# A change to a kernel

A Trainium2 kernel in raw Bass. Each change is traced through the code before it is run; then its result is given, and at the end why.

## The inputs

From the reference program:

~~~python
D_MODEL = 1024
BATCH = 1
SEQ = 256
DEPTH = 1
CHUNK = 64
N_META = 16
META_PAD = (CHUNK - N_META % CHUNK) % CHUNK
RMS_EPS = 1e-6
GLA_HEADS = 4
GLA_DK = D_MODEL // 8
GLA_DV = D_MODEL // 4
GLA_GATE_RANK = 16
GLA_GATE_NORM = 16.0
GLA_QK = GLA_HEADS * GLA_DK
GLA_VW = GLA_HEADS * GLA_DV
SSD_D_INNER = 2 * D_MODEL
SSD_HEADDIM = 64
SSD_HEADS = SSD_D_INNER // SSD_HEADDIM
SSD_GROUPS = 4
SSD_HPG = SSD_HEADS // SSD_GROUPS
SSD_STATE = 128
SSD_CONV = 4
SSD_BC = SSD_GROUPS * SSD_STATE
SSD_XBC = SSD_D_INNER + 2 * SSD_BC
PEER_HEADS = 8
PEER_N_KEYS = 128
PEER_N_EXPERTS = PEER_N_KEYS * PEER_N_KEYS
PEER_KEY_DIM = 256
PEER_HALF = PEER_KEY_DIM // 2
PEER_TOPK = 16
PEER_BLOCK = 256
IN_SPLITS = (GLA_QK, GLA_QK, GLA_VW, GLA_VW, GLA_GATE_RANK, SSD_D_INNER, SSD_XBC, SSD_HEADS, D_MODEL, D_MODEL)
IN_WIDTH = GLA_QK * 2 + GLA_VW * 2 + GLA_GATE_RANK + SSD_D_INNER + SSD_XBC + SSD_HEADS + 2 * D_MODEL
DEPTH_2 = 2
N_A_LAYERS = DEPTH_2 // 2
RET_HEADS = 4
def setup_inputs(seed=0):
    out = dict(first_inputs(seed))
    for name, value in second_inputs(seed + 1).items():
        if name != "x":
            out[name + "_2"] = value
    return out
def setup_inputs(seed=0):
    import zlib
    import numpy as np
    out = dict(_drawn_inputs(seed))
    spreads = {}
    factors = {'ret_norm_post_2': 3.301, 'kv_norm_2': 4.5, 'sb_norm_pre_2': 4.268, 'sb_norm_post_2': 4.96}
    for name, (base, spread) in spreads.items():
        noise = np.random.default_rng([zlib.crc32(name.encode()), seed]).standard_normal(out[name].shape)
        drawn = base * np.exp(spread * noise) if base else spread * noise
        out[name] = __import__('jax').numpy.asarray(drawn.astype(out[name].dtype))
    for name, factor in factors.items():
        out[name] = (out[name] * factor).astype(out[name].dtype)
    return out
~~~

## The kernel

This version passes the check below. Parts that the changes do not touch are left out, as marked.

~~~python
import math
from contextlib import ExitStack
import numpy as np
import concourse.bass as bass
from concourse import mybir
F32 = mybir.dt.float32
F32R = mybir.dt.float32r
U32 = mybir.dt.uint32
ALU = mybir.AluOpType
ACT = mybir.ActivationFunctionType
AX = mybir.AxisListType
D = 1024
NM = 16
TX = 256
T = NM + TX
NTOP = 16
EPS = 1e-6
CH = 1024
NR = 4
NS = 5
# ... lines 21 to 27 stand in the diff
NPAR = P_GATE2 + 512
B_FFN, B_FIN, B_RPOST, B_SPOST, B_D = 0, 1024, 2048, 3072, 4096
C_ID, C_SCAN, C_AHEAD, C_IOTA = 0, 128, 128 + 4 * T, 384 + 4 * T
NC1 = C_IOTA + 16
E_COS, E_SIN, E_RET, E_NTRI, E_NONE, E_STRICT, E_LIM = 0, 256, 512, 2048, 2176, 2304, 2432
NC2 = 2560
class Engine:
    def __init__(self, sem, chained):
        self.sem, self.chained = sem, chained
# ... lines 37 to 39 left out
    def __call__(self, make, *after, signal=True, chain=None):
        after = list(after)
        if (self.chained if chain is None else chain) and self.n:
            after.append((self.sem, self.n))
# ... lines 44 to 49 left out
        self.program.append((waits, make, signal))
# ... lines 51 to 63 left out
def flat(points):
    out = []
    for p in points:
        if p is None:
# ... lines 68 to 70 left out
        if isinstance(p, tuple) and len(p) == 2 and not isinstance(p[0], (tuple, list)) and isinstance(p[1], int):
            out.append(p)
# ... lines 73 to 76 left out
def gates_and_xs():
    at = [8240, 5136]
    out = []
    for which in GATES_XS:
        out.append(("T", "w_in", at[which], 1, 1024))
# ... lines 82 to 100 left out
def chunk_plan():
    chunks = []
    for kind, name, c0, n, k in tile_order():
        width, rows = (128, 1024) if kind == "T" else (512, 256)
        group = 4 if kind == "T" and k > 1024 else 1
        chunks += [(kind, name, c0 + width * (g + i), kk, k) for g in range(0, n, group) for kk in range(k // rows)
                   for i in range(group)]
    return chunks
PEER_END = next(n for n, c in enumerate(chunk_plan()) if c[1] == "ret_w_in_2")
def build(nc, stream, par, rows, con1, con2, xin, meta, subk, peer_uv, out, stage=99, debug=None):
    chunks = chunk_plan()
    ctx = ExitStack()
    with ctx:
# ... lines 114 to 118 left out
        SLAB = sb("SLAB", [128, 2 * NS * CH + 2 * XW])
        slab_at = nc.sbuf_base - 4 * (2 * NS * CH + 2 * XW)
        def in_slab(name, at, n):
            return nc.alloc_sbuf_tensor_at(name, [128, n], F32R, offset=slab_at + 4 * at)
        whi = [in_slab(f"whi{i}", CH * i, CH) for i in range(NS)]
        wlo = [in_slab(f"wlo{i}", CH * (NS + i), CH) for i in range(NS)]
        XH = in_slab("XH", 2 * NS * CH, XW)
        XL = in_slab("XL", 2 * NS * CH + XW, XW)
# ... lines 127 to 131 left out
        ps = [ctx.enter_context(nc.psum_tensor(f"ps{i}", [128, 512], F32)) for i in range(8)]
        scr = nc.dram_tensor("scr", [2, 32, 128], F32).ap()
        PE = Engine(sem("s_pe"), False)
        A = Engine(sem("s_act"), True)
# ... lines 136 to 139 left out
        ident = C1[:, C_ID:C_ID + 128]
        def par_(c, n=1):
            return PAR[:, c:c + n]
        places = {}
        def place(name, at, n):
            assert at + n <= ARENA, name
            places[name] = (at, n)
            return AR[:, at:at + n]
# ... lines 148 to 154 left out
        loaded, split, used = {}, {}, {}
        state = {"load": 0, "split": 0, "next": 0, "limit": PEER_END, "fence": None, "hold": None}
        def load(i):
            if i < len(chunks) and i == state["load"]:
                state["load"] += 1
                loaded[i] = dma(SP, raw[i % NR][:, :], stream[i], s_raw[i % NR], split.get(i - NR), state["hold"])
        def do_split(i):
            if i < min(len(chunks), state["limit"]) and i == state["split"]:
                state["split"] += 1
                r, h, l = raw[i % NR][:, :], whi[i % NS], wlo[i % NS]
                free = (used.get(i - NS), state["fence"])
                a = A(lambda e: e.activation(h[:, :], r, ACT.Copy), loaded[i], free, chain=False)
                b = V(lambda e: e.tensor_tensor(l[:, :], r, h[:, :].bitcast(F32), ALU.subtract), a, loaded[i], free,
                      chain=False)
                split[i] = (a, b)
                load(i + NR)
        def next_chunk(kind):
            i = state["next"]
            assert chunks[i][0] == kind, (i, chunks[i], kind)
            state["next"] = i + 1
            for n in range(state["split"], i + AHEAD + 1):
                do_split(n)
            return i
        bank_free = {i: None for i in range(8)}
        ring = {"at": 0, "steps": 1, "banks": (0, 1, 2, 3)}
        def stream_bank():
            ring["at"] += 1
            return ring["banks"][ring["at"] % len(ring["banks"])]
        sides, mid = [], []
        def side_step(every=1):
            if sides and ring["steps"] >= every:
                try:
                    next(sides[0])
                except StopIteration:
                    sides.pop(0)
        def side_all():
            while sides:
                side_step()
        def triple(out_ap, st_h, st_l, mv_h, mv_l, first, last, sig, *after):
            pairs = [(st_h, mv_h), (st_h, mv_l), (st_l, mv_h)]
            for n, (s, m) in enumerate(pairs):
# ... lines 196 to 202 left out
        def stream_T(consumers, x_off, stride, x_ready):
            kt = chunks[state["next"]][4] // 128
            group = 4 if kt > 8 else 1
            for c0 in range(0, len(consumers), group):
                banks = [stream_bank() for _ in range(group)]
                for kk in range(kt // 8):
                    for b, (t0, n, use) in zip(banks, consumers[c0:c0 + group]):
                        o = ps[b][:, 0:n]
                        i = next_chunk("T")
                        for k in range(8):
# ... lines 213 to 216 left out
                            tok = triple(o, whi[i % NS][:, ws], wlo[i % NS][:, ws], XH[:, xs], XL[:, xs], kg == 0, kg == kt - 1,
                                         k == 7, split[i], at_k(x_ready, kg), bank_free[b])
                            if k == 3:
                                while mid:
# ... lines 221 to 226 left out
        def stream_N(blocks, ktiles, x_off, stride, t0, x_ready, use, xh=XH, xl=XL, pick=None):
            for blk in range(blocks):
                banks = [stream_bank(), stream_bank()]
                for kk in range(ktiles // 2):
                    j = next_chunk("N")
                    for tt in range(2):
                        o = ps[banks[tt]][:, :]
                        for k in range(2):
# ... lines 235 to 238 left out
                            hi, lo = (xh[:, xs], xl[:, xs]) if pick is None else pick(kg, tt)
                            tok = triple(o, hi, lo, whi[j % NS][:, ws], wlo[j % NS][:, ws], kg == 0,
                                         kg == ktiles - 1, k == 1, split[j], at_k(x_ready, kg), bank_free[banks[tt]])
                        if kk == ktiles // 2 - 1:
                            bank_free[banks[tt]] = use(blk, tt, o, tok)
# ... lines 244 to 248 left out
        def mm(out_ap, l, r, start, stop, sig, *after, onto=False):
            return PE(lambda e: e.matmul(out_ap, l, r, start=start, stop=stop, skip_group_check=onto), *after, signal=sig)
        def tr(out_ap, in_ap, sig, *after):
            return PE(lambda e: e.transpose(out_ap, in_ap, ident), *after, signal=sig)
        def split_to(at, src, gain, *after, xh=XH, xl=XL):
            if gain is None:
                a = A(lambda e: e.activation(at(xh), src, ACT.Copy), *after)
                return V(lambda e: e.tensor_tensor(at(xl), src, at(xh).bitcast(F32), ALU.subtract), a, *after)
            a = A(lambda e: e.activation(at(xh), src, ACT.Copy, scale=gain), *after)
            return V(lambda e: e.scalar_tensor_tensor(at(xl), src, gain, at(xh).bitcast(F32), ALU.mult, ALU.subtract), a, *after)
        def diagonals(dst, scale, *after):
            V(lambda e: e.tensor_scalar(dst[:, 0, :], ident, scale[:, 0:1], None, ALU.mult), *after)
            return V(lambda e: e.tensor_scalar(dst[:, 1, :], ident, scale[:, 1:2], None, ALU.mult))
        def turned(b, at, src, f, diag, *after):
            mm(ps[b][:, at:at + 128], src[:, 0, f], diag[:, 0, :], True, True, False, *after)
            return mm(ps[b][:, at + 128:at + 256], src[:, 1, f], diag[:, 1, :], True, True, True)
# ... lines 265 to 296 left out
        for c in range(5):
# ... lines 298 to 305 left out
            if c in (2, 4):
                do_split(c // 2 - 1)
            if c:
                for k in (2 * c - 2, 2 * c - 1):
# ... lines 310 to 314 left out
                    x_ready[k] = bank_free[b] = split_to(lambda X, k=k: X[:, k * T:k * T + T], ps[b][:, 0:T], par_(P_LNMIX + k),
# ... lines 316 to 340 left out
        pts = {}
        def cons_small(o, tok):
            pts["small"] = A(lambda e: e.copy(SMT[:, :], o), tok)
            return pts["small"]
        def cons_k(h):
            def use(o, tok):
                pts[f"k{h}"] = A(lambda e: e.copy(kT[:, h, :], o), tok)
                if h == 3:
                    sides.append(gates_side())
# ... lines 350 to 356 left out
        def cons_v(f):
            def use(o, tok):
                pts[f"v{f}"] = A(lambda e: e.copy(vT[:, f, :], o), tok)
                return pts[f"v{f}"]
            return use
        def gates_side():
            for h in range(4):
                b = 4 + h % 4
                tok = mm(ps[b][:, 0:T], PAR[32:48, P_GATE2 + h * 128:P_GATE2 + h * 128 + 128], SMT[32:48, :], True, True, True,
                         pts["small"], bank_free[b], c_ready)
                bank_free[b] = V(lambda e, h=h, b=b: e.tensor_scalar(GX[:, h, :], ps[b][:, 0:T], par_(P_BGATE + h), None,
# ... lines 368 to 395 left out
            W = slice(0, 32)
            dx, de, dn, ds_, dq, dp = (dts[W, j, :] for j in range(6))
# ... lines 398 to 446 left out
        def gla_side():
# ... lines 448 to 483 left out
            X = slice(16, T)
            V(lambda e: e.tensor_tensor(chunked(qS[:, :, :], 0), chunked(qT[:, :, :], 0), chunked(GX[:, :, X], 0), ALU.mult), qs,
              pts["eG"], last)
            V(lambda e: e.tensor_tensor(qE1[:, :, :, :], chunked(qT[:, :, :], 1), chunked(GX[:, :, X], 1), ALU.mult))
            yield
            V(lambda e: e.tensor_tensor(kEn[:, :, :], kT[:, :, X], GE[:, :, X], ALU.mult), pts["eGn"])
            yield
            V(lambda e: e.tensor_tensor(qEn[:, :, :], qT[:, :, :], GE[:, :, X], ALU.mult), qs)
            yield
            prod = V(lambda e: e.tensor_tensor(kE[:, :, :], kT[:, :, X], GX[:, :, X], ALU.mult))
            yield
            prod = V(lambda e: e.tensor_tensor(chunked(qS[:, :, :], 1), qE1[:, :, :, :],
                                               chunked(GX[:, :, X], 0)[:, :, :, 63:64].broadcast_to([128, 4, 2, 64]), ALU.mult))
# ... lines 497 to 499 left out
            def features(i, v):
                for g in range(2):
# ... lines 502 to 506 left out
                    bank_free[b] = pts["ox"] = split_to(
                        lambda X, g=g, i=i: X[:, 8 * T:].rearrange("p (j g t) -> p j g t", g=2, t=TX)[:, :, g, 128 * i:128 * i + 128],
                        ps[b][:, :].rearrange("p (j t) -> p j t", j=4), par_(P_GLAN + g), tok)
# ... lines 510 to 512 left out
            def attention(i):
                c0, c1 = slice(128 * i, 128 * i + 64), slice(128 * i + 64, 128 * i + 128)
                for h in range(4):
                    a, z = slice(128 * h, 128 * h + 64), slice(128 * h + 64, 128 * h + 128)
                    w = slice(64 * h, 64 * h + 64)
                    mm(ps[4][L, a], kEn[:, h, c0], qS[:, h, c0], True, True, False, prod, bank_free[4], bank_free[7])
                    mm(ps[4][R, z], kEn[:, h, c1], qE1[:, h, i, :], True, True, False)
                    mm(ps[7][L, w], kE[:, h, c0], qEn[:, h, c0], True, True, False)
                    mm(ps[7][R, w], kE[:, h, c1], qEn[:, h, c1], True, True, False)
                    tok = mm(ps[4][L, z], KC[:, h, i, :], qE1[:, h, i, :], True, True, h == 3)
                at = attS[:, i, :, :]
                full, part = (ps[b][:, 0:n].rearrange("p (h t) -> p h t", h=4) for b, n in ((4, 512), (7, 256)))
                mask = C1[:, C_AHEAD:C_AHEAD + 256].bitcast(U32).rearrange("p (h t) -> p h t", h=4)
                A(lambda e: e.copy(at[L, :, :], full[L, :, :]), tok, att_zero)
                a = bank_free[4] = A(lambda e: e.copy(at[R, :, 64:128], full[R, :, 64:128]))
                V(lambda e: e.copy_predicated(at[L, :, 0:64], mask[L, :, :], part[L, :, :]), a)
                return V(lambda e: e.copy_predicated(at[R, :, 64:128], mask[R, :, :], part[R, :, :]))
            for i in range(2):
# ... lines 531 to 535 left out
                for h in range(4):
                    o = ps[5 + h // 2][:, (h % 2) * 256:(h % 2) * 256 + 256]
                    mm(o, qS[:, h, 128 * i:128 * i + 128], SGLA[:, h, :], True, False, False, pts["SGLA"], bank_free[5], bank_free[6])
                    otok = mm(o, attS[:, i, h, :], vN[:, i, h * 256:h * 256 + 256], False, True, h == 3, v)
# ... lines 540 to 559 left out
        stream_T([(0, T, cons_small)] + [(0, T, cons_k(h)) for h in range(4)] + [(NM, TX, cons_q(h)) for h in range(4)]
                 + [(0, T, cons_v(f)) for f in range(8)], 0, T, x_ready)
        def use_g(blk, tt, o, tok):
            pts[f"sg{tt}"] = a = A(lambda e: e.activation(SG[:, tt, blk * 512:blk * 512 + 512], o, ACT.Silu), tok)
            return a
        stream_N(2, 8, 0, T, NM, x_ready, use_g)
        sides.append(gla_side())
# ... lines 567 to 588 left out
        def silu():
            while late:
                f, dst, v = late.pop()
                pts[f"c{f}"] = A(lambda e: e.activation(dst, dst, ACT.Silu), v)
        def conv(f, dst, first_free):
            def use(o, tok):
                p = f % 2
                a = A(lambda e: e.copy(XP[:, p, 3:3 + T], o), tok, xp_free[p], v0)
                w = P_CONVW + 4 * f
                a = d = A(lambda e: e.activation(dst, o, ACT.Identity, bias=par_(P_CONVB + f), scale=par_(w + 3)), first_free())
                for j in range(3):
                    v = V(lambda e, j=j: e.scalar_tensor_tensor(dst, XP[:, p, j:j + T], par_(w + j), dst, ALU.mult, ALU.add), d)
                xp_free[p] = v
                silu()
                late.append((f, dst, v))
# ... lines 604 to 611 left out
        def until(*keys):
            while any(k not in pts for k in keys):
                assert sides, keys
                side_step()
        def decays(g):
# ... lines 617 to 620 left out
            for i in range(2):
                cols = slice(16 + 128 * i, 144 + 128 * i)
                tok = mm(ps[7][:, 128 * i:128 * i + 128], BT[:, g, cols], CT[:, g, cols], True, True, i == 1, bank_free[7],
# ... lines 624 to 626 left out
            A(lambda e: e.copy(cbm[0:64, :, :], two[0:64, :, :]), tok, cbm_zero, pts.get(f"M{g - 2}"))
            cb = bank_free[7] = A(lambda e: e.copy(cbm[64:128, :, 64:128], two[64:128, :, 64:128]))
# ... lines 629 to 644 left out
        def first_side():
            nonlocal cbm_zero
            cbm_zero = V(lambda e: e.memset(CBM[:, :, :, :], 0.0), pts["ox"])
            for n, (i, c0) in enumerate(((2, 0), (0, 16), (1, 144))):
# ... lines 649 to 651 left out
                pts["bn"] = bank_free[b] = A(lambda e, i=i, b=b: e.copy(BN[:, i, :], ps[b][:, :]), tok, pts["ox"])
                yield
            yield from decays(0)
        def ssd_side(g):
# ... lines 656 to 683 left out
            tok = mm(ps[6][:, :], BN[0:16, 2, 128 * g:128 * g + 128], XE[0:16, 1, :], True, True, True, xe[2], bank_free[6], pts["bn"])
            s_ready = bank_free[6] = A(lambda e: e.copy(SS[:, :], ps[6][:, :]), tok, pts.get("pe_ssd"))
# ... lines 686 to 690 left out
            for i in range(2):
                cols = slice(16 + 128 * i, 144 + 128 * i)
                tok = mm(ps[5][:, :], CT[:, g, cols], SS[:, :], True, True, True, s_ready, bank_free[5])
                if i == 0:
                    u = mm(ps[6][:, :], BN[:, 0, 128 * g:128 * g + 128], XE[:, 0, :], True, True, True, bank_free[6], xe[0])
# ... lines 696 to 707 left out
                for r in range(8):
                    tok = mm(ps[4][:, 64 * r:64 * r + 64], Mg[:, i, r, :], XD[:, i, 64 * r:64 * r + 64], True, True, r == 7,
# ... lines 710 to 725 left out
        ring["steps"] = 2
# ... lines 727 to 730 left out
        sides.append(first_side())
        def conv_x(f):
            inner = conv(f, XSG[:, (f // 4) % 2, f % 4, :], lambda: pts[f"xsg{f // 4 - 2}"] if f >= 8 else pts["KD"])
            def use(o, tok):
# ... lines 735 to 737 left out
                if f % 4 == 3:
                    sides.append(ssd_side(f // 4))
                return r
            return use
        gates = [(NM, TX, cons_gate(GA[:, f, :], f"ga{f}")) for f in range(8)] + [(NM, TX, cons_gate(GB[:, f, :], f"gb{f}")) for f in range(8)]
# ... lines 743 to 753 left out
        stream_T([(0, TX, cons_ya(f)) for f in range(8)], 8 * T, TX, pts["ox"])
        def use_z(blk, tt, o, tok):
            zs = ZS[:, tt, :]
            a = A(lambda e: e.activation(zs, o, ACT.Silu), tok, pts.get(f"zs{tt}"))
            until(f"y{blk}{tt}")
            yg = Y[:, tt, 512 * blk:512 * blk + 512]
            c = 16 + 2 * blk + tt
            pts[f"zs{tt}"] = v = V(lambda e: e.tensor_tensor(yg, yg, zs, ALU.mult), a)
            q = A(lambda e: e.activation(zs, yg, ACT.Square, accum_out=SM[:, c:c + 1]), v)
            pts[f"zs{tt}"] = pts[f"zq{blk}{tt}"] = q
            if tt and blk < 3:
                sides.append(y_side(blk))
            return a
        y_at = [8 * T + TX * f if f < 8 else TX * (f - 8) for f in range(16)]
        DY = place("DY", 0, 512).rearrange("p (b i c) -> p b i c", b=2, i=2)
        def y_side(g):
# ... lines 770 to 772 left out
            v = diagonals(dg, SM[:, c:c + 2], pts.get(f"yd{g - 2}"))
            yield
            while g > 1 and "z_done" not in pts:
# ... lines 776 to 778 left out
            for j in range(4):
# ... lines 780 to 782 left out
                pts[f"yT{f}"] = bank_free[b] = split_to(lambda X, f=f: X[:, y_at[f]:y_at[f] + TX], ps[b][:, 0:TX],
                                                        par_(P_SSDN + f), tok, pts["ya_done"], pts.get("z_done"))
# ... lines 785 to 791 left out
        sides.append(last)
        H = place("H", 25600, 2048).rearrange("p (i d) -> p i d", i=2)
        h_in = dma(SP, H[:, :, :], x_tiles, s_xr, [pts[f"xsg{g}"] for g in range(4)])
# ... lines 795 to 800 left out
        def mix_features():
            while mixed:
                f = mixed.pop(0)
                mx[f] = split_to(lambda X, f=f: X[:, TX * f:TX * f + TX], GA[:, f, :], 0.5, pts[f"m{f}"], xh=MXH, xl=MXL)
        def cons_yb(f):
            def use(o, tok):
                v = V(lambda e: e.scalar_tensor_tensor(GB[:, f, :], GB[:, f, :], 1.0, o, ALU.add, ALU.mult), tok, pts[f"gb{f}"])
                pts[f"m{f}"] = V(lambda e: e.tensor_tensor(GA[:, f, :], GA[:, f, :], GB[:, f, :], ALU.add))
                mixed.append(f)
                return v
            return use
        def mix_side():
            for f in range(4):
                while f"m{f}" not in pts:
# ... lines 815 to 817 left out
        sides.append(mix_side())
        stream_T([(0, TX, cons_yb(f)) for f in range(8)], y_at, TX, yt_ready)
        side_all()
        mix_features()
        yt_done = PE.now()
        ring["steps"] = 1
        GW = place("GW", 2048, 1024)
        gw_in = dma(SP, GW, rows[0:1, B_FFN:B_FFN + 1024].broadcast_to([128, 1024]), s_rows, pts["y31"], pts["m7"])
        SUBK = place("SUBK", 6144, 2048)
# ... lines 827 to 833 stand in the diff
        def square(src, tt, blk, *after, base=24, scratch=None):
            c = base + 2 * blk + tt
            into = HN[:, tt, 512 * blk:512 * blk + 512] if scratch is None else scratch
            sq[tt, blk] = A(lambda e: e.activation(into, src, ACT.Square, accum_out=SM[:, c:c + 1]),
                            *after)
            return sq[tt, blk]
        def row_rstd(base=24):
            V(lambda e: e.tensor_tensor(SM[:, base:base + 2], SM[:, base:base + 2], SM[:, base + 2:base + 4], ALU.add), sq)
# ... lines 842 to 844 left out
        part, xr = {}, {}
        def h_features(blk):
            for k in range(4 * blk, 4 * blk + 4):
                b = k % 4 + 4 * (1 - blk)
                f = slice(128 * k, 128 * k + 128)
                tr(ps[b][:, 0:128], H[:, 0, f], False, part[blk, 0], bank_free[b])
                t = tr(ps[b][:, 128:256], H[:, 1, f], True, part[blk, 1])
                xr[k] = bank_free[b] = split_to(lambda X, k=k: X[:, TX * k:TX * k + TX], ps[b][:, 0:TX], par_(P_FFN + k), t, yt_done)
        def first_half():
            while (0, 1) not in part:
                yield
            yield
            h_features(0)
            yield
        sides.append(first_half())
        stream_N(2, 8, 0, TX, 0, mx, use_out, xh=MXH, xl=MXL)
        side_all()
# ... lines 862 to 868 stand in the diff
        QT = place("QT", 13824, 1024).rearrange("p (b f t) -> p b f t", b=2, f=2)
        S = [place(f"S{i}", 8192 + 2048 * i, 2048).rearrange("p (f k) -> p f k", f=16) for i in range(2)]
        def scores(fs):
            h = fs[0] // 2
            b, j0, n = 6 + h % 2, fs[0] % 2, len(fs)
            for i in range(2):
                for f in fs:
                    j = f % 2
                    t = mm(ps[b][:, 256 * i + 128 * j:256 * i + 128 * j + 128], QT[:, h % 2, j, 128 * i:128 * i + 128],
                           SUBK[:, 128 * f:128 * f + 128], True, True, i == 1 and f == fs[-1], pts[f"pq{f}"], sk_in, bank_free[b])
            pts[f"st{h}"] = t
            for i in range(2):
                a = A(lambda e, i=i: e.activation(
                    S[i][:, fs[0]:fs[0] + n, :], ps[b][:, 256 * i + 128 * j0:256 * i + 128 * (j0 + n)].rearrange("p (f k) -> p f k", f=n),
                    ACT.Copy, scale=SM[:, 24 + i:25 + i]), t, pts["r"], yt_done)
# ... lines 884 to 890 left out
        def second_scores():
            scores([1])
            sides.append(peer_side())
        def cons_pq(f):
            def use(o, tok):
                h = f // 2
                pts[f"pq{f}"] = A(lambda e: e.copy(QT[:, h % 2, f % 2, :], o), tok, pts.get(f"st{h - 2}"))
                if f < 2:
                    mid.append(second_scores if f else first_scores)
                elif f % 2 and f < 15:
                    mid.append(lambda: scores([f - 1, f]))
# ... lines 902 to 905 left out
        TF = place("TF", 12352, 32).rearrange("p (s k) -> p s k", s=2)
        BV = place("BV", 12384, 16)
        BI = place("BI", 12400, 16)
        AB = place("AB", 12416, 32).rearrange("p (s k) -> p s k", s=2)
        AF = place("AF", 12448, 32).rearrange("p (s k) -> p s k", s=2)
        SEL = place("SEL", 12480, 32).rearrange("p (s k) -> p s k", s=2)
        CAND = place("CAND", 12512, 256)
        EQ = place("EQ", 12768, 512).rearrange("p (s k a) -> p s k a", s=2, k=16)
# ... lines 914 to 920 stand in the diff
        slots += [SUBK]
        slots += [SLAB[:, 2048 * j:2048 * j + 2048] for j in range(NS)]
        slots += [SLAB[:, 2 * NS * CH + XW * j:2 * NS * CH + XW * j + 2048] for j in range(2)]
        s_uv = [sem(f"s_uv{j}") for j in range(len(slots))]
        iota16 = C1[:, C_IOTA:C_IOTA + 16]
        idx_pt, w_pt, c_pt = {}, {}, {}
        def best16(vals, idx, src):
            V(lambda e: e.max(vals[:, 0:8], src))
# ... lines 929 to 932 left out
        def topk(n):
# ... lines 934 to 951 left out
            V(lambda e: e.tensor_reduce(SEL, EQ, AX.X, ALU.add))
# ... lines 953 to 957 left out
            w_pt[n] = V(lambda e: e.tensor_scalar(w, w, SM[:, 29:30], None, ALU.mult))
        first_topk = topk(0)
        slot_of, holds, uv_in, read = {}, {}, {}, {}
        dot_pt, gelu_pt, c_pt = {}, {}, {}
        def unit_done(u):
            last = PEER_END - 1
            return used.get(last - (last - u) % NS)
        def slot_free(j):
# ... lines 966 to 972 stand in the diff
                units = [unit_done((2 * (j - TILES) + n) % NS) for n in range(2)]
                return None if None in units else tuple(units)
            return used.get(PEER_END - 1)
        def slot_for(m):
            names = [j for j in range(len(slots) if m < LAST_WIDE else TILES) if slot_free(j)]
            return min(names, key=lambda j: holds.get(j, -1)) if names else None
        def gather(m):
            j = slot_for(m)
            if j is None:
                return False
            free = slot_free(j)
            slot_of[m], holds[j] = j, m
# ... lines 985 to 988 left out
            G(lambda e: e.indirect_dma_start(slots[j], None, peer_uv, bass.IndirectOffsetOnAxis(ap=col, axis=0)).then_inc(s, 16),
              idx_pt[m // 16], free, signal=False, chain=False)
            uv_in[m] = (s, dma_count[s.name])
            return True
        def dot(m):
            h, i = divmod(m // 16, 2)
            u = slots[slot_of[m]][:, 0:1024]
            at = 16 * h + m % 16
            dot_pt[m] = V(lambda e: e.tensor_tensor_reduce(u, u, HN[:, i, :], 1.0, 0.0, ALU.mult, ALU.add, AV[:, i, at:at + 1]),
                          uv_in[m], chain=False)
# ... lines 999 to 1009 left out
        def expert(m, c_ready):
            n, k = divmod(m, 16)
            h, i = divmod(n, 2)
            d, v = DG[:, m % 4, :], slots[slot_of[m]][:, 1024:2048]
            c = slice(16 * h + k, 16 * h + k + 1)
            if c_ready is None:
                a = V(lambda e: e.tensor_scalar(d, ident, CC[:, i, c], WT[:, i, c], ALU.mult, ALU.mult), gelu_pt[m], dg_free.get(m - 4))
            else:
                a = A(lambda e: e.activation(d, ident, ACT.Copy, scale=CC[:, i, c]), c_ready, dg_free.get(m - 4), chain=False)
            for half in range(2):
                t = mm(ps[2 * i + half][:, :], d, v[:, 512 * half:512 * half + 512], h == 0 and k == 0, h == 7 and k == 15,
                       half == 1, a, uv_in[m], bank_free[2 * i + half])
            dg_free[m] = read[m] = t
            pts[f"ffn{i}"] = t
# ... lines 1024 to 1029 stand in the diff
                while m_next < limit and (m_next // 16 in idx_pt) and gather(m_next):
                    m_next += 1
            def weighed():
                ms = waiting.pop(0)
                if len(ms) > 1:
                    weigh(ms)
                for x in ms:
                    expert(x, c_pt.get(ms[0]))
            gathers()
            for _ in range(4):
                yield
            group, quiet = [], []
# ... lines 1042 to 1050 stand in the diff
                while quiet and ("st7" in pts or quiet[0][-1] + 3 <= m):
# ... lines 1052 to 1058 stand in the diff
                    h = n_ahead // 2
                    if n_ahead < 16 and f"s{2 * h + 1}" in pts and n_ahead <= m // 16 + 2 and next(ahead, "end") == "end":
                        n_ahead += 1
                        ahead = topk(n_ahead) if n_ahead < 16 else iter(())
                if n_ahead == 16 and "cs" not in pts:
# ... lines 1064 to 1078 stand in the diff
        gfin = place("gfin", 9216, 1024)
        J = place("J", 10240, 512)
        CS = place("CS", 13824, 512)
        s_cs = sem("s_cs")
        rp = {}
        def finish_tile(i):
            hs, added = [H[:, i, 512 * half:512 * half + 512] for half in range(2)], {}
            for half, hh in enumerate(hs):
                added[half] = bank_free[2 * i + half] = V(
                    lambda e, hh=hh, b=2 * i + half: e.tensor_tensor(hh, hh, ps[b][:, :], ALU.add), pts[f"ffn{i}"])
                yield
            if i:
                low = read[max(x for x, j in slot_of.items() if j >= TILES + NS)]
                for k in range(8):
                    b = 4 + k if k < 4 else k - 4
                    f = slice(128 * k, 128 * k + 128)
                    tr(ps[b][:, 0:128], H[:, 0, f], False, bank_free[b])
                    t = tr(ps[b][:, 128:256], H[:, 1, f], True, added[k // 4])
                    rp[k] = bank_free[b] = split_to(lambda X, k=k: X[:, TX * k:TX * k + TX], ps[b][:, 0:256], SM[:, 32 + k:33 + k], t,
                                                    low, pts["gain"])
            for half, hh in enumerate(hs):
                square(hh, i, half, added[half], base=16, scratch=J)
                yield
            for half, hh in enumerate(hs):
# ... lines 1103 to 1106 left out
                square(hg, i, half, v, base=20, scratch=J)
        ring.update(banks=(4, 5), steps=1)
        stream_T([(0, TX, cons_pq(f)) for f in range(16)], 0, TX, xr)
        scores([14, 15])
        side_all()
        for _ in finish_tile(1):
            pass
        ring.update(banks=(4, 5, 7), steps=1)
# ... lines 1115 to 1118 left out
        both, v1, v2, r2, rr = SM[:, 16:20], SM[:, 440:442], SM[:, 442:444], SM[:, 18:20], SM[:, 20:22]
# ... lines 1120 to 1127 left out
        DN = place("DN", 25088, 256).rearrange("p (i c) -> p i c", i=2)
        def features(src, scale, gains, offs, free):
            v = diagonals(DN, scale)
            x = {}
            for k in range(8):
                b, at = 4 + k % 4, k // 4 * 256
                t = turned(b, at, src, slice(128 * k, 128 * k + 128), DN, v, bank_free[b])
                x[k, 0] = bank_free[b] = split_to(lambda X, k=k: X[:, offs[0] + TX * k:offs[0] + TX * k + TX], ps[b][:, at:at + 256],
                                                  par_(gains[0] + k), t, free)
            for k in range(8 if len(gains) > 1 else 0):
                b, at = 4 + k % 4, k // 4 * 256
                x[k, 1] = bank_free[b] = split_to(lambda X, k=k: X[:, offs[1] + TX * k:offs[1] + TX * k + TX], ps[b][:, at:at + 256],
                                                  par_(gains[1] + k), bank_free[b], free)
            return [{k: x[k, n] for k in range(8)} for n in range(len(gains))]
        def tables():
            v = diagonals(DN, rr)
            ones = V(lambda e: e.memset(J[:, 0:128], 1.0), sq)
            for i in range(2):
                t = mm(ps[6][:, 128 * i:128 * i + 128], J[:, 0:128], DN[:, i, :], True, True, i == 1, v, ones, bank_free[6])
# ... lines 1147 to 1170 left out
        def cons_rope(f):
            def use(o, tok):
                j = 2 * (f // 2 % 2) + f % 2
                a = A(lambda e: e.copy(RX[:, j, :], o), tok, rope_free.get(j))
                if f % 2:
                    held_ropes.append((f, a))
                if f == 3:
                    tables()
                while f >= 3 and held_ropes:
# ... lines 1180 to 1182 left out
        stream_T([(0, TX, cons_rope(f)) for f in range(16)], 0, TX, xr)
        for i in range(2):
            pts["hf"] = V(lambda e, i=i: e.scalar_tensor_tensor(H[:, i, :], H[:, i, :], SM[:, 16 + i:17 + i], gfin, ALU.mult, ALU.mult))
        ring["banks"] = (0, 1, 2, 3)
        def wide_features(keys, at, homes=None):
            x = {}
            at_home = (lambda f: (XH, XL, at[f])) if homes is None else homes
            def make(upto, free):
                while len(x) < upto:
# ... lines 1192 to 1196 left out
                    bank_free[b] = x[f] = split_to(lambda X, c=c: X[:, c:c + TX], ps[b][:, 0:TX], None, tok, free, xh=hi, xl=lo)
            def ready(k):
                make(min(16, k + 4), n_done)
# ... lines 1200 to 1204 left out
        ret_at = [8 * TX + TX * f if f < 8 else TX * (f - 8) for f in range(16)]
        make_ret, ret_ready, _ = wide_features(lambda f, i: f"on{f // 4}{i}", ret_at)
        def ret_side():
            for h in range(4):
                b, sc = 4 + h % 2, SC[:, h % 2, :]
                for j, (q0, o0, n) in enumerate(((0, 0, 256), (128, 256, 128))):
                    for kk in range(2):
                        t = mm(ps[b][:, o0:o0 + n], QR[:, 8 + 2 * h + kk, 128 * j:128 * j + 128], QR[:, 2 * h + kk, q0:q0 + n],
# ... lines 1213 to 1216 left out
                while f"v{h}" not in ret:
                    yield
                for i in range(2):
                    mm(ps[6 + i][:, :], sc[:, 128 * i:128 * i + 128], VN[:, 0, 512 * h:512 * h + 512], True, i == 0, False, v,
                       ret[f"v{h}"], bank_free[6], bank_free[7])
                    if i:
                        t = mm(ps[7][:, :], sc[:, 256:384], VN[:, 1, 512 * h:512 * h + 512], False, True, True)
                pts[f"ro{h}"] = t
                for i in range(2):
# ... lines 1226 to 1230 left out
                    bank_free[6 + i] = pts[f"on{h}{i}"] = A(lambda e, o=o, h=h, i=i: e.copy(ON[:, i, 512 * h:512 * h + 512], o), v)
# ... lines 1232 to 1237 left out
            for h in range(4):
                while f"g{h}" not in ret:
# ... lines 1240 to 1253 left out
        def use_v(blk, tt, o, tok, scale=1.0):
            a = A(lambda e: e.activation(VN[:, tt, 512 * blk:512 * blk + 512], o, ACT.Copy, scale=scale), tok)
            if tt:
                ret[f"v{blk}"] = a
            return a
        def use_sg(blk, tt, o, tok, scale=1.0):
            a = A(lambda e: e.activation(SGR[:, tt, 512 * blk:512 * blk + 512], o, ACT.Silu, scale=scale), tok)
            if tt:
                ret[f"g{blk}"] = a
            return a
        sides.append(ret_side())
        SR = SM[:, 120:122]
        kept = V(lambda e: e.tensor_copy(SR, rr))
        def use_vg(blk, tt, o, tok):
            scale = SR[:, tt:tt + 1]
            return use_v(blk, tt, o, (tok, kept), scale) if blk < 4 else use_sg(blk - 4, tt, o, tok, scale)
        stream_N(8, 8, 0, TX, 0, xr, use_vg)
        n_done = PE.now()
        side_all()
        YY = place("YY", 4608, 2048).rearrange("p (i d) -> p i d", i=2)
        def use_y(blk, tt, o, tok):
            y = YY[:, tt, 512 * blk:512 * blk + 512]
            a = square(o, tt, blk, tok, scratch=J2)
            pts["yy"] = V(lambda e: e.tensor_tensor(y, o, GR[:, 512 * blk:512 * blk + 512], ALU.mult), a, gr_in)
            return pts["yy"]
        gr_in = dma(SP, GR, rows[0:1, B_RPOST:B_RPOST + 1024].broadcast_to([128, 1024]), s_rows, pts["hf"])
        J2 = place("J2", 20992, 512)
        A(lambda e: e.activation(SM[:, 30:31], SM[:, 30:31], ACT.Sqrt))
        stream_N(2, 16, ret_at, TX, 0, ret_ready, use_y)
        n_done = PE.now()
        def post(dst, squares):
            done = {}
            for half in range(2):
                for i in range(2):
                    f = slice(512 * half, 512 * half + 512)
                    y = YY[:, i, f]
                    v = done[half, i] = V(lambda e, i=i, f=f, y=y: e.scalar_tensor_tensor(
                        dst[:, i, f], y, SM[:, 24 + i:25 + i], H[:, i, f], ALU.mult, ALU.add), h_read if squares else None)
# ... lines 1292 to 1334 stand in the diff
        WW = place("WW", 21760, 768).rearrange("p (b c) -> p b c", b=2)
        ret = {}
        held_copies = []
        def cons_copy(dst, key, scale):
            def use(o, tok):
# ... lines 1340 to 1346 stand in the diff
                    done = bank_free[b] = pts[name] = V(lambda e, o=o, d=d, by=by: e.scalar_tensor_tensor(d, o, by, RB, ALU.mult, ALU.mult),
# ... lines 1348 to 1354 stand in the diff
            strict = K2[:, E_STRICT:E_STRICT + 128].unsqueeze(1).broadcast_to([128, 2, 128])
            lim = K2[:, E_LIM:E_LIM + 128].unsqueeze(1).broadcast_to([128, 2, 128])
            st = {}
            def scores(h):
                b, u = 4 + 2 * (h % 2), UU[:, h % 2, 0:384]
                mm(ps[b][:, 0:256], KS[:, h, 0:128], QS[:, h, :], True, True, False, pts[f"ks{h}"], pts[f"qs{h}"], bank_free[b])
                t = mm(ps[b + 1][:, 0:128], KS[:, h, 128:256], QS[:, h, 128:256], True, True, True, bank_free[b + 1])
                V(lambda e: e.tensor_scalar(u[:, 0:256], ps[b][:, 0:256], 1.0, None, ALU.mult), t, st.get(("r", h - 2)))
# ... lines 1363 to 1369 left out
            def sums(h):
                b, u, w = 4 + 2 * (h % 2), UU[:, h % 2, 0:384], WW[:, h % 2, 0:384]
                mm(ps[b][:, 0:256], ntri, u[:, 0:256], False, True, False, st["u", h], onto=True)
                mm(ps[b][:, 128:256], none, u[:, 256:384], False, True, False, onto=True)
                t = st["r", h] = mm(ps[b + 1][:, 0:128], ntri, u[:, 256:384], False, True, True, onto=True)
# ... lines 1375 to 1378 left out
            def outs(h):
                b, w = 4 + 2 * (h % 2), WW[:, h % 2, 0:384]
                vv = [VN[:, i, 256 * h:256 * h + 256] for i in range(2)]
                mm(ps[b][:, 0:256], w[:, 0:128], vv[0], True, True, False, st["w", h], bank_free[b], ret[f"v{h // 2}"])
                mm(ps[b][:, 256:512], w[:, 128:256], vv[0], True, False, False)
                t = st["o", h] = mm(ps[b][:, 256:512], w[:, 256:384], vv[1], False, True, True)
                a = A(lambda e: e.copy(ON[:, :, 256 * h:256 * h + 256], ps[b][:, :].rearrange("p (i c) -> p i c", i=2)), t)
# ... lines 1386 to 1391 left out
            while "qs0" not in pts:
# ... lines 1393 to 1396 left out
            def gates():
                for h in range(8):
                    while f"g{h // 2}" not in ret or ("e", h) not in st:
# ... lines 1400 to 1403 left out
            for h in range(8):
# ... lines 1405 to 1407 left out
                while h < 7 and f"qs{h + 1}" not in pts:
# ... lines 1409 to 1419 left out
                while f"v{h // 2}" not in ret:
# ... lines 1421 to 1425 left out
            ring["steps"] = 3
            for f in range(12):
                while f"on{f // 2}1" not in pts:
# ... lines 1429 to 1435 left out
        make_sb, sb_ready, sb_pick = wide_features(
            lambda f, i: f"on{f // 2}{i}", None, lambda f: (XH, XL, TX * f) if f < 8 else (*spare, TX * (f - 8)))
        sides.append(sb_side())
        ring["steps"] = 2
        stream_T([(0, TX, cons_copy(QS[:, f, :], f"qs{f}", 128.0 ** -0.5)) for f in range(8)], 8 * TX, TX, xsb)
        stream_N(4, 8, 0, TX, 0, xkv, lambda blk, tt, o, tok: use_v(blk, tt, o, (tok, pts["rb"]), RH[:, tt:tt + 1]))
        ret["v_done"] = PE.now()
        stream_N(4, 8, 8 * TX, TX, 0, xsb, lambda blk, tt, o, tok: use_sg(blk, tt, o, tok, RH[:, tt:tt + 1]))
        n_done = PE.now()
        side_all()
        A(lambda e: e.activation(SM[:, 30:31], SM[:, 30:31], ACT.Sqrt))
        YY = place("YY", 8704, 2048).rearrange("p (i d) -> p i d", i=2)
        stream_N(2, 16, 0, TX, 0, sb_ready, use_y, pick=sb_pick)
# ... lines 1449 to 1452 left out
        for (half, i), t in v.items():
# ... lines 1454 to 1457 left out
def finish(env):
    nc, PE, A, V, G, SP, debug = (env[k] for k in ("nc", "PE", "A", "V", "G", "SP", "debug"))
    if debug is not None:
# ... lines 1461 to 1467 left out
def lay_stream(inp):
# ... lines 1469 to 1476 left out
    chunks = chunk_plan()
    out = np.zeros((len(chunks), 128, CH), np.float32)
    for n, (kind, name, c0, kk, k) in enumerate(chunks):
# ... lines 1480 to 1486 left out
def lay_params(inp):
# ... lines 1488 to 1501 left out
    put(P_KVN, columns(inp["kv_norm_2"]))
    put(P_SBN, columns(inp["sb_norm_pre_2"]))
# ... lines 1504 to 1526 left out
        at = E_RET + 384 * h
# ... lines 1528 to 1547 left out
def kernel(**inputs):
# ... lines 1549 to 1552 left out
    for name, a in lay_out(inputs).items():
# ... lines 1554 to 1556 left out
    o = nc.dram_tensor("out_0", (TX, D), F32, kind="ExternalOutput").ap()
    build(nc, out=o, **args)
    r = _run(nc, [arrays], core_ids=[0])
    return r.results[0]["out_0"].reshape(1, TX, D)
~~~

## The check

Each version is built for the chip and then run in the instruction-level simulator with its race detector on. The run must end, and the outputs must be finite and agree with the reference within bounds. A version can fail by a data race, a semaphore race, a deadlock, NaN or inf, wrong values, a read of memory that it has not written, or a refusal by the build. The simulator fills memory that was never written with NaN and refuses most reads of bytes that still belong to an earlier tile.

## Change 1, to the kernel above

~~~diff
--- before.py
+++ after.py
@@ -21,7 +21,7 @@
 AHEAD = 4
 XW = 8 * T + 8 * TX
 ARENA = 27648
-LAST_WIDE = 236
+LAST_WIDE = 240
 NEG = -3.0e38
 P_LNMIX, P_BGATE, P_GLAN, P_CONVW, P_CONVB, P_DTB, P_ALOG, P_SSDN = 0, 8, 12, 14, 110, 134, 135, 136
 P_RPRE, P_KVN, P_SBN, P_FFN, P_FIN, P_GATE2 = 152, 160, 168, 176, 184, 192
@@ -827,7 +827,8 @@
         def use_out(blk, tt, o, tok):
             h = H[:, tt, 512 * blk:512 * blk + 512]
             v = part[blk, tt] = V(lambda e: e.tensor_tensor(h, h, o, ALU.add), tok, h_in)
-            square(h, tt, blk, v)
+            if blk == 0:
+                square(h, tt, blk, v)
             return v
         HN = place("HN", 0, 2048).rearrange("p (i d) -> p i d", i=2)
         sq = {}
@@ -862,7 +863,10 @@
         wo_done = PE.now()
         def second_half():
             h_features(1)
+            for i in range(2):
+                square(H[:, i, 512:1024], i, 1, part[1, i])
             pts["r"] = row_rstd()
+        def weighted_rows():
             for i in range(2):
                 pts["hn"] = V(lambda e, i=i: e.tensor_tensor(HN[:, i, :], H[:, i, :], GW, ALU.mult), gw_in, sq)
         mid.append(second_half)
@@ -914,7 +918,7 @@
         DG = place("DG", 13280, 512).rearrange("p (b c) -> p b c", b=4)
         IDX, WT, AV, CC = (C1[:, C_SCAN + 256 * j:C_SCAN + 256 * j + 256].rearrange("p (i n) -> p i n", i=2) for j in range(4))
         IDX = IDX.bitcast(U32)
-        slots = [place(f"UV{j}", at, 2048) for j, at in enumerate((2048, 4096, 14848, 16896, 18944, 20992, 23040))]
+        slots = [place(f"UV{j}", at, 2048) for j, at in enumerate((4096, 14848, 16896, 18944, 20992, 23040, 2048))]
         EARLY, TILES = 9, 10
         high = 8 * T
         slots += [SLAB[:, 2 * NS * CH + XW * j + high:2 * NS * CH + XW * j + high + 2048] for j in range(2)]
@@ -966,7 +970,7 @@
             if j in holds:
                 return read.get(holds[j])
             if j < EARLY:
-                return (pts["hn"], wo_done)
+                return (pts["hn"], wo_done) if j == 6 else (pts["r"], wo_done, yt_done)
             if j < TILES:
                 return pts.get("st7")
             if j < TILES + NS:
@@ -1024,6 +1028,7 @@
         def peer_side():
             for _ in range(3):
                 next(first_topk)
+            weighted_rows()
             ahead, n_ahead, m_next, waiting = first_topk, 0, 0, []
             def gathers(limit=256):
                 nonlocal m_next
@@ -1042,9 +1047,15 @@
             for m in range(256):
                 dot(m)
                 group.append(m)
+                if 255 in uv_in and m >= LAST_WIDE + 3 and m % 2:
+                    if state["fence"] is None:
+                        state["fence"] = read[max(x for x, j in slot_of.items() if TILES <= j < TILES + NS)]
+                        state["limit"], state["hold"] = len(chunks), uv_in[255]
+                    if state["split"] < PEER_END + NS:
+                        do_split(state["split"])
                 while waiting and "st7" in pts:
                     weighed()
-                size = 4 if m < 244 else 2 if m < 254 else 1
+                size = 4 if m < 228 else 2 if m < 254 else 1
                 if len(group) == size:
                     quiet.append(group)
                     group = []
@@ -1052,7 +1063,7 @@
                     ms = quiet.pop(0)
                     gelu(ms)
                     waiting.append(ms)
-                while waiting and m >= 244:
+                while waiting and m >= 228:
                     weighed()
                 gathers()
                 if m < 24 or m % 3 == 0:
@@ -1064,15 +1075,9 @@
                     pts["cs"] = dma(SP, CS, con2[:, E_COS:E_COS + 512], s_cs, pts["st7"])
                     pts["gfin"] = dma(SP, gfin, rows[0:1, B_FIN:B_FIN + 1024].broadcast_to([128, 1024]), s_rows, idx_pt[15])
                     pts["gain"] = V(lambda e: e.tensor_tensor(SM[:, 32:40], par_(P_FIN, 8), par_(P_RPRE, 8), ALU.mult))
-                if 255 in uv_in and m >= LAST_WIDE + 5 and m % 2:
-                    if state["fence"] is None:
-                        state["fence"] = read[max(x for x, j in slot_of.items() if TILES <= j < TILES + NS)]
-                        state["limit"], state["hold"] = len(chunks), uv_in[255]
-                    if state["split"] < PEER_END + NS:
-                        do_split(state["split"])
-                if m == LAST_WIDE + 6:
+                if m == LAST_WIDE + 1:
                     tile0 = finish_tile(0)
-                if m >= LAST_WIDE + 6:
+                if m >= LAST_WIDE + 1:
                     next(tile0, None)
                 yield
             yield
@@ -1292,43 +1297,41 @@
                     if squares:
                         square(dst[:, i, f], i, half, v, base=20, scratch=J2)
             return done
-        xkv, xsb, ht = {}, {}, {}
-        HT = place("HT", 12800, 2048).rearrange("p (k t) -> p k t", k=8)
-        def h_part(k, b):
+        xkv, xsb = {}, {}
+        turned_at = [(4 + k % 4, k // 4 * 256) for k in range(8)]
+        for k in range(8):
+            b, at = turned_at[k]
             for i in range(2):
-                mm(ps[b][:, 128 * i:128 * i + 128], H[:, i, 128 * k:128 * k + 128], ident, i == 0, False, False, pts["hf"],
-                   bank_free[b], onto=True)
-        homes = {k: (4, 5, 6, 7, 0, 1, 2, 3)[k] for k in range(8)}
-        for k in range(4):
-            h_part(k, homes[k])
+                h_read = mm(ps[b][:, at + 128 * i:at + 128 * i + 128], H[:, i, 128 * k:128 * k + 128], ident, k < 4 and i == 0, False,
+                            k == 7 and i == 1, pts["hf"], bank_free[b], onto=True)
         row_rstd()
         dn = diagonals(DN, SM[:, 24:26])
         for k in range(8):
-            b = homes[k]
-            if k > 3:
-                h_part(k, b)
+            b, at = turned_at[k]
             for i in range(2):
-                t = mm(ps[b][:, 128 * i:128 * i + 128], YY[:, i, 128 * k:128 * k + 128], DN[:, i, :], False, i == 1, i == 1, dn,
-                       pts["yy"], onto=True)
-            xkv[k] = split_to(lambda X, k=k: X[:, TX * k:TX * k + TX], ps[b][:, 0:256], par_(P_KVN + k), t, n_done)
-            ht[k] = bank_free[b] = A(lambda e, k=k, b=b: e.copy(HT[:, k, :], ps[b][:, 0:256]), xkv[k])
-        h_read = t
+                t = mm(ps[b][:, at + 128 * i:at + 128 * i + 128], YY[:, i, 128 * k:128 * k + 128], DN[:, i, :], False, k > 3 and i == 1,
+                       i == 1, dn, pts["yy"], onto=True)
+            xkv[k] = split_to(lambda X, k=k: X[:, TX * k:TX * k + TX], ps[b][:, at:at + 256], par_(P_KVN + k), t, n_done)
+        dn_read = t
         v = post(H, True)[1, 1]
         gr_in = dma(SP, GR, rows[0:1, B_SPOST:B_SPOST + 1024].broadcast_to([128, 1024]), s_rows, v)
         row_rstd(20)
         RH = SM[:, 20:22]
         RB = place("RB", 25344, 256)
         def spread_roots():
-            v = diagonals(DN, RH, h_read)
+            v = diagonals(DN, RH, dn_read)
             ones = V(lambda e: e.memset(J2[:, 0:128], 1.0), sq)
             for i in range(2):
                 t = mm(ps[6][:, 128 * i:128 * i + 128], J2[:, 0:128], DN[:, i, :], True, True, i == 1, v, ones, bank_free[6])
             pts["rb"] = bank_free[6] = V(lambda e: e.tensor_copy(RB, ps[6][:, 0:256]), t)
         def sb_features():
-            for k in range(8):
-                xsb[k] = split_to(lambda X, k=k: X[:, 8 * TX + TX * k:8 * TX + TX * k + TX], HT[:, k, :], par_(P_SBN + k), ht[k], n_done)
-                if k % 2:
-                    yield
+            for n in range(4):
+                for k in ((2, 6), (0, 4), (1, 5), (3, 7))[n]:
+                    b, at = turned_at[k]
+                    xsb[k] = bank_free[b] = split_to(lambda X, k=k: X[:, 8 * TX + TX * k:8 * TX + TX * k + TX], ps[b][:, at:at + 256],
+                                                     par_(P_SBN + k), xkv[k], n_done)
+                yield
+                yield
         KS = place("KS", 4608, 2048).rearrange("p (f t) -> p f t", f=8)
         QS = place("QS", 6656, 2048).rearrange("p (f t) -> p f t", f=8)
         UU = place("UU", 20992, 768).rearrange("p (b c) -> p b c", b=2)
@@ -1340,7 +1343,6 @@
                 held_copies.append((ring["banks"][ring["at"] % 4], o, tok, dst, key, scale))
                 if key == "ks3":
                     spread_roots()
-                    sides.append(sb_features())
                 done = None
                 while "rb" in pts and held_copies:
                     b, o, tok, d, name, by = held_copies.pop(0)
@@ -1348,7 +1350,9 @@
                                                         tok, v)
                 return done
             return use
+        sides.append(sb_features())
         stream_T([(0, TX, cons_copy(KS[:, f, :], f"ks{f}", 1.0)) for f in range(8)], 0, TX, xkv)
+        side_all()
         def sb_side():
             ntri, none = K2[:, E_NTRI:E_NTRI + 128], K2[:, E_NONE:E_NONE + 128]
             two = lambda ap: ap.rearrange("p (n c) -> p n c", n=3)[:, 0:3:2, :]
~~~

### Trace

1. Hunks in order.
 - `LAST_WIDE` goes from 236 to 240.
 - `use_out` squares only block 0. `second_half` squares block 1. The HN product moves to `weighted_rows`, called in `peer_side`.
 - The UV slots are reordered, so the tile at 2048 becomes j = 6.
 - `slot_free` for j < 9 waits for `hn` only at j = 6. The others wait for `r`, `wo_done`, `yt_done`.
 - The early-split block moves to just after `dot(m)`, with threshold LAST_WIDE + 3. Groups of two start at m = 228. `finish_tile(0)` starts at LAST_WIDE + 1.
 - HT goes. The H and YY sums for kv live in banks 4–7, two k per bank, and `sb_features` reads PSUM directly. `h_read` and `dn_read` become separate tokens.
 - `sb_features` is queued before the KS stream, with `side_all()` after it.

2. Squares. `second_half` runs `square(H[:, i, 512:1024], i, 1, part[1, i])`, which writes `sq[i, 1]` before `pts["r"] = row_rstd()`. `row_rstd` waits for `sq`, so all four columns SM[24:28] are written first. `square` uses HN as scratch, and `weighted_rows` passes `sq` before it overwrites HN. This closes.

3. Does `pts["hn"]` exist when a slot is tested? `weighted_rows()` stands before the first `gathers()`, and `second_half` ran from `mid` before the scores needing `pts["r"]`. Both names exist.

4. Can `dot(0)` read HN before it is written? The dot is `chain=False` and waits only for `uv_in[m]`, whose gather need no longer wait for `hn`. The two HN writes are V calls without `chain=False`. If V is chained as A is, as the explicit `chain=False` on dots suggests, the write for i = 1 waits for the write for i = 0, so V has seen HN[:, 0] complete before `dot(0)`. Dots 0–15 use i = 0. Dot 16 is the first with i = 1, and the `topk` steps of trips m < 24 put chained V work in between. The Trainium skill's VectorE page says that program order alone does not protect such a read, but here the waits do.

5. Slots. GW occupies 2048..3072 and is read by `hn`; only j = 6 (2048..4096) covers it, and it waits for `hn`. The tiles at 4096 and at 14848..25088 wait for `r` (V and A work through the squares), for `wo_done` (PE reads of the mix) and for `yt_done`. SUBK 6144..8192, S and H at 25600 do not meet them. No overlap is seen in the printed places.

6. Tail of the expert loop.
 - 228 is a multiple of four, so groups align. Group (238, 239) closes at m = 239, and `while waiting and m >= 228` issues its experts in that trip if `st7` is known.
 - At m = 241, `finish_tile(0)` takes `pts["ffn0"]`. Tile 0 ends with n = 14, m = 224..239, so that token is final. Banks 0 and 1 are read while experts 240 and on write 2 and 3.
 - The fence is `read[max(x ...)]` with x ≤ 239, known since trip 239, so there is no missing key at m ≥ 243.
 - With ten tile slots, gathers reach about 249 at trip 239, 251 at 241, 253 at 243 and 255 at 245. The splits then fall in trips 247, 249, 251, 253, 255: five, which is NS. Should fewer fall there, `next_chunk` does the rest, as `limit` is already raised.

7. Written bits in banks 4–7. For k = 0, bank 4, column 0, i = 0 has start true and clears the whole bank's bits. Columns 128..255 and, for k = 4, 256..511 have start false on clear bits and overwrite. The YY products then add to set bits. No other start falls on these banks between. The values are right. `stop` stays false for k < 4 until the other half finishes; by the PSUM page stop has no effect on the chip.

8. Tokens. Only k = 7, i = 1 of the H pass signals, and `h_read` ends as that token. TensorE finishes matmuls in order, so `post(H, True)` overwrites H only after all H reads. `dn_read` is the last YY matmul, so DN is rewritten safely.

9. Who orders the YY matmuls of k = 4..7 against the reads of k = 0..3?
 - For k = 0 the matmuls write `ps[4][:, 0:256]`; then `xkv[0] = split_to(... ps[b][:, at:at + 256] ...)` makes A read bank 4, then V read bank 4.
 - PE goes on with k = 1, 2, 3 in banks 5, 6, 7, then k = 4: `mm(ps[b][:, at + 128 * i:...], YY..., DN..., dn, pts["yy"], onto=True)` with b = 4, at = 256.
 - Its waits are `dn` and `pts["yy"]` only. Neither `xkv[0]` nor `bank_free[4]` is passed; `bank_free[b]` is not set in this loop, and PE is `Engine(sem("s_pe"), False)`, unchained.
 - The same holds for k = 5, 6, 7 against `xkv[1]`, `xkv[2]`, `xkv[3]`.

10. Does the disjoint column range excuse it? The bytes differ (0..255 against 256..511), but both lie in one 2 KiB bank and all four quadrants. The Trainium skill's PSUM page states that a TensorE write and a ScalarE or VectorE access in the same bank and quadrant at once raise a collision even at disjoint columns. Six matmuls separate k = 0's pair from k = 4's, so actual overlap depends on timing, but no wait forbids it. The replaced code gave each k its own bank in `homes`; `features`, with the same two-per-bank layout, passes `bank_free[b]` to its matmuls. This is an unordered bank access.

11. The later reads. `sb_features` takes pair (2, 6) first, so `bank_free[6]` becomes `xsb[6]`; V being chained, that covers both halves before `spread_roots` at ks3 writes bank 6, if the side has stepped by then. The stepping line is left out. The KS stream stays on banks 0–3. `side_all()` fills `xsb` before QS. XH from 8·TX is free after `n_done`. These close.

12. Weighing. The slots, HN, fence and tail hold. The one open fault is step 9: PE writing halves of banks 4–7 while A or V may still read the other half, with no semaphore between. Values would be right if timing keeps them apart, and a detector that looks only at bytes would let it through, so a pass remains quite possible. The forecast is a PSUM bank conflict.

Verdict before the run: it fails with a data race (chance of passing: 45 in 100).

### Result

The version failed with a data race.

~~~text
PsumBankConflict: PSUM bank conflict (core 0): Activation READ(ps4) and the earlier PE WRITE(ps4) both use PSUM bank 4, partitions 0-31, and nothing orders them: the earlier instruction is PE instruction #4660 and engine Activation is only synchronized with PE instructions through #4652.
Prior Instruction I-6412 :  PE Matmult out=[dt.float32@ps4_set+384:[[512, 128], [1, 128]]] in=[dt.float32@AR_set+25216:[[27648, 128], [1, 128]], dt.float32@AR_set+6144:[[27648, 128], [1, 128]]] start_tensor_calc=False stop_tensor_calc=True tile_size=(128, 128) tile_position=(0, 0)  update:S[s_pe]++1
Current Instruction I-10027 : ACT Activation wait:S[s_act]>=960 out=[dt.float32r@XH_59_set:[[4224, 128], [1, 256]]] in=[dt.float32@ps4_set:[[512, 128], [1, 256]], 0, dt.float32@PAR_set+160:[[704, 128], [1, 1]], 0] func=ActivationFunctionType.Copy  update:S[s_act]++1
~~~

## Trying a fix

Step 9 found it. The read of `ps4` at 0 with `PAR_set+160` is `xkv[0]`; PE #4660, writing `ps4_set+384` from `YY` at 6144 and `DN` at 25216, is k = 4, i = 1, eight matmuls past #4652. In `sb_features`, V reading k's half and A reading k + 4's are equally unordered.

~~~diff
--- before.py
+++ after.py
@@ -1307,10 +1307,14 @@
         row_rstd()
         dn = diagonals(DN, SM[:, 24:26])
-        for k in range(8):
-            b, at = turned_at[k]
-            for i in range(2):
-                t = mm(ps[b][:, at + 128 * i:at + 128 * i + 128], YY[:, i, 128 * k:128 * k + 128], DN[:, i, :], False, k > 3 and i == 1,
-                       i == 1, dn, pts["yy"], onto=True)
-            xkv[k] = split_to(lambda X, k=k: X[:, TX * k:TX * k + TX], ps[b][:, at:at + 256], par_(P_KVN + k), t, n_done)
+        for k0 in range(4):
+            for k in (k0, k0 + 4):
+                b, at = turned_at[k]
+                for i in range(2):
+                    t = mm(ps[b][:, at + 128 * i:at + 128 * i + 128], YY[:, i, 128 * k:128 * k + 128], DN[:, i, :], False,
+                           k > 3 and i == 1, i == 1, dn, pts["yy"], onto=True)
+            for k in (k0, k0 + 4):
+                b, at = turned_at[k]
+                xkv[k] = bank_free[b] = split_to(lambda X, k=k: X[:, TX * k:TX * k + TX], ps[b][:, at:at + 256], par_(P_KVN + k), t,
+                                                 n_done, bank_free[b])
         dn_read = t
         v = post(H, True)[1, 1]
@@ -1330,5 +1334,5 @@
                     b, at = turned_at[k]
                     xsb[k] = bank_free[b] = split_to(lambda X, k=k: X[:, 8 * TX + TX * k:8 * TX + TX * k + TX], ps[b][:, at:at + 256],
-                                                     par_(P_SBN + k), xkv[k], n_done)
+                                                     par_(P_SBN + k), xkv[k], n_done, bank_free[b])
                 yield
                 yield
~~~

Both halves of a bank are now finished before either is read, and the second half's A read waits for the first half's V read, in both feature passes. `t` is still k = 7 at the end, so `dn_read` holds, and the waits form no cycle. The remaining risk is a fault later in the run: `spread_roots` overwrites bank 6 at `ks3`, which is right only if `sb_features` has stepped by then, and the stepping line is left out. A pass is likely. Chance of passing: 80 in 100.

The patched version passed the check.

The pass confirms the added order in the simulator, whose PSUM conflict check goes by bank and partitions; the patched version was not run on a chip. The patch cures the fault and keeps two k per bank. It gives up an overlap: k's read now also waits for k + 4's matmuls, and the two halves' reads follow one another. The `bank_free[b]` added in `sb_features` was not tested alone. Nothing printed orders `spread_roots` after `xsb[2]` except the stepping of the side, which is left out. Its matmuls already wait for `bank_free[6]`, but that is `xsb[6]` only once the side has stepped; stepping the side until `xsb[6]` exists would be firmer.

## Why change 1 failed

The deciding rule is in the message and on the Trainium skill's PSUM page: two engines in one bank and quadrant need an order, even at disjoint columns. Before the change `homes` gave every k its own bank, so no later k wrote a bank that was still being read.

On a chip, overlap in time raises `PSUM_COLLISION` and mostly corrupts the read (not run).

The trace in hindsight. Steps 9 and 10 decided it and hold. The result settles step 12's doubt about a detector that "looks only at bytes": this one goes by bank and partitions. The message names only k = 4 against k = 0; the same conflict in banks 5, 6 and 7 is likely.

Step 4 supposed V's chaining and step 11 took it as given; its construction is left out. Step 4 also leaned on unprinted `topk` lines, and step 11 on the unprinted line that steps the side.

"These close" in step 11 and "The one open fault" in step 12 claimed too much, for the same rule covers two engines' reads. In `sb_features`, Activation's read of bank 6 for `xsb[6]` waits for `xkv[6]` and `n_done`, not for V's read of that bank for `xsb[2]`. In the YY loop, Activation's read for `xkv[4]` likewise has no wait for V's read for `xkv[0]`. The message reports neither; the patched version orders both through `bank_free[b]`.

To carry over. When a change packs two accumulators into one PSUM bank, check that every matmul into either half comes before the other engines' reads of that bank or waits for them, and that two engines' reads of its halves are ordered too, since disjoint columns give no protection.
